# Hybrid layer: four-branch token mixer, cross-attention and feed-forward block

A Trainium2 kernel in Tile, and a series of changes to it. Each change is traced through the code, then its result is given.

The kernel takes 512 tokens of width 1024 through a mixer with four branches (differential attention `a`, forget-gated attention `f`, a 31-tap convolution with layer norm `c`, a 3-tap gated convolution `d`), then cross-attention over 256 memory rows and a feed-forward block of width 2816. Matmul operands are split into F32R high and low parts, and `mm3` adds three products in PSUM. The main job loop emits the weight blocks, and `Background` interleaves generator tasks such as `a_task`, `f_task` and `conv_norm_task` between them, which fixes the code order. Tiles share few slots per tag ("e" three, "qk", "y8" and "y8b" two), and PSUM is eight banks, two each for "mm", "av", "sc" and "tr". Tile tracks reads and writes, adds the waits, and hands out the slots of a tag in code order.

## The inputs

The reference program's inputs, by name, type and shape:

~~~text
x: float32 [1, 512, 1024]
mem: float32 [1, 256, 1024]
norm_mix_pre: float32 [1, 1024]
norm_mix_post: float32 [1, 1024]
w_in: float32 [1, 1024, 5640]
b_fgt: float32 [1, 8]
lam_q1: float32 [1, 64]
lam_k1: float32 [1, 64]
lam_q2: float32 [1, 64]
lam_k2: float32 [1, 64]
diff_norm: float32 [1, 128]
b_glu: float32 [1, 1024]
conv_dw: float32 [1, 31, 512]
conv_dw_b: float32 [1, 512]
conv_ln_g: float32 [1, 512]
conv_ln_b: float32 [1, 512]
sc_w: float32 [1, 3, 512]
w_branch: float32 [1, 4, 512, 1024]
w_gate: float32 [1, 1024, 4096]
b_gate: float32 [1, 4096]
w_out: float32 [1, 1024, 1024]
norm_x_pre: float32 [1, 1024]
norm_x_post: float32 [1, 1024]
norm_mem: float32 [1, 1024]
w_xq: float32 [1, 1024, 512]
w_xkv: float32 [1, 1024, 1024]
w_xo: float32 [1, 512, 1024]
norm_ffn_pre: float32 [1, 1024]
norm_ffn_post: float32 [1, 1024]
w_up: float32 [1, 1024, 5632]
ffn_dw: float32 [1, 3, 5632]
ffn_dw_b: float32 [1, 5632]
w_down: float32 [1, 2816, 1024]
~~~

## The kernel

This version passes the check below. Parts that the changes do not touch are left out, as marked.

~~~python
import math
from collections import deque
from contextlib import ExitStack
from types import SimpleNamespace
import concourse.bass as bass
import concourse.tile as tile
from concourse import mybir
from concourse._compat import with_exitstack
F32 = mybir.dt.float32
F32R = mybir.dt.float32r
AF = mybir.ActivationFunctionType
ALU = mybir.AluOpType
AX = mybir.AxisListType
PSUM = bass.MemoryType.PSUM
DRAM = bass.MemoryType.DRAM
P = 128
S = 512
D = 1024
NT = S // P
NK = D // P
BR = 512
HD = 64
MEM = 256
DFF = 2816
NF = DFF // P
EPS = 1e-6
WB = 2 * 520
LINE = 256
HALF_SHIFT = 16
BIG = -float(2.0 ** 100)
LAMBDA_INIT = 0.8 - 0.6 * math.exp(-0.3 * 0)
O_AQ, O_AK, O_AV, O_FQ, O_FK, O_FV, O_FG = 0, 512, 1024, 1536, 2048, 2560, 3072
O_CA, O_CG, O_SX, O_SB, O_SC = 3080, 3592, 4104, 4616, 5128
class Background:
    def __init__(self, rate, width):
        self.queue, self.rate, self.width = [], rate, width
        self.clock = self.last = self.credit = 0.0
    def add(self, gen, name):
        self.queue.append([name, gen, 0.0])
    def step(self, task):
        try:
            cost, wait = next(task[1])
# ... lines 43 to 47 left out
    def tick(self):
        self.credit = min(self.credit + (self.clock - self.last) * self.rate, 4.0)
        self.last = self.clock
        for task in list(self.queue[:self.width]):
            while self.credit > 0 and task in self.queue and task[2] <= self.clock:
                self.credit -= self.step(task)
    def drain(self, name):
        while any(t[0] == name for t in self.queue):
            for task in [t for t in self.queue if t[0] == name][:self.width]:
                self.step(task)
@with_exitstack
def hybrid_layer(ctx: ExitStack, tc: tile.TileContext, a: dict, out: bass.AP):
    nc = tc.nc
    V, A, G, PE, SP = nc.vector, nc.scalar, nc.gpsimd, nc.tensor, nc.sync
    gp = ctx.enter_context(tc.tile_pool(name="g", bufs=1))
    psum = ctx.enter_context(tc.tile_pool(name="ps", bufs=4, space=PSUM))
    dram = ctx.enter_context(tc.tile_pool(name="dr", bufs=1, space=DRAM))
    turn_of = SimpleNamespace(n=0, shared=True)
    def bank(tag=None):
        if tag is None:
            turn_of.n += 1
            tag = "av" if turn_of.shared and turn_of.n % 2 else "mm"
        return psum.tile([P, 512], F32, tag=tag, name=f"ps_{tag}", bufs=2)
    def share(shared):
        return None, None, lambda: vars(turn_of).update(n=1, shared=shared)
# ... lines 73 to 76 left out
    ident = gp.tile([P, P], F32, name="ident")
# ... lines 78 to 80 left out
    nhalf = gp.tile([P, 8], F32, name="nhalf")
# ... lines 82 to 84 left out
    small = {n: gp.tile([P, k], F32, name=n) for n, k in (("lam", 1), ("bfg", 8), ("s_dn", 1))}
    ht_tiles = [gp.tile([P, NK, S], F32R, tag=n, name=n) for n in ("hth", "htl")]
    w_tiles, w_used = {}, {"wh": 0, "wl": 0}
    def space(pool, name, n):
        if n:
            pool.tile([P, n // 4], F32, name=name)
    for i in range(8):
        n = ("wh", "wl")[i % 2]
        w_tiles[n, i // 2] = gp.tile([P, WB], F32R, tag=f"{n}{i // 2}", name=n)
        if i == 0:
            small.update((n, gp.tile([P, k], F32, name=n)) for n, k in (("s_b_gate", 32), ("s_b_glu", 8), ("s_ln_g", 4)))
        elif i < 6:
            n = ("fz_raw", "fz", "fe", "fu", "fd")[i - 1]
            small[n] = gp.tile([P, NT * 8], F32, name=n)
# ... lines 99 to 101 left out
    small.update((n, gp.tile([P, k], F32, name=n)) for n, k in (("cq", NT * 8), ("s_ln_b", 4)))
    space(gp, "gap7", 160)
    def weights_tile(kind):
        i = w_used[kind]
        w_used[kind] += 1
        return w_tiles.pop((kind, i), None) or gp.tile([P, WB], F32R, tag=f"{kind}{i % 4}", name=kind)
    def split(ps, hi, lo, scale=None):
        if scale is None:
            A.copy(hi, ps)
            V.tensor_tensor(lo, ps, hi.bitcast(F32), ALU.subtract)
        else:
            A.activation(hi, ps, AF.Copy if isinstance(scale, float) else AF.Identity, scale=scale)
            V.scalar_tensor_tensor(lo, ps, scale, hi.bitcast(F32), ALU.mult, ALU.subtract)
    def same(ins):
        return ins
    def load_raw(src, shape, order=same, more=False):
# ... lines 118 to 124 left out
        else:
            raw = gp.tile([P, WB], F32, tag="wr", name="wr", bufs=2)
        t = raw[:, :n]
        order(SP.dma_start(t.rearrange("p (k c) -> p k c", k=shape[1]) if len(shape) == 3 else t, src))
        return raw, shape
    def split_weights(raw, shape, low=V, order=same, shift=0):
        n = int(math.prod(shape[1:]))
        hi, lo = weights_tile("wh"), weights_tile("wl")
        names = "k c" if len(shape) == 3 else "c"
        form = f"p ({names}) -> p {names}"
        def view(t):
            return t.rearrange(form, k=shape[1]) if len(shape) == 3 else t
# ... lines 137 to 139 left out
        return view(hi), view(lo)
    def load_weights(src, shape, low=V, order=same, shift=0, more=False):
        return split_weights(*load_raw(src, shape, more=more), low, order, shift)
    def cols(w, c0, n=P, k0=0, nk=NK):
        return w[k0 * P:(k0 + nk) * P, c0:c0 + n].rearrange("(k p) c -> p k c", p=P), [P, nk, n]
# ... lines 145 to 167 left out
    def matmul(ps, lhs, rhs, start, stop):
        PE.matmul(ps, lhs, rhs, start=start, stop=stop)
        bg.clock += max(int(math.prod(rhs.shape[1:])), 256) * 0.00042
    def transpose(ps, x, n=P):
        PE.transpose(ps, x, ident[:n, :n])
        bg.clock += 0.107
    def mm3(ps, w_hi, w_lo, x_hi, x_lo, first, last):
        matmul(ps, w_hi, x_hi, first, False)
        matmul(ps, w_hi, x_lo, False, False)
        matmul(ps, w_lo, x_hi, False, last)
    def channel_major(ps, w, act, sl=slice(0, S)):
        hi, lo = w
        nk = hi.shape[1]
        for k in range(nk):
            mm3(ps[:, sl], hi[:, k, :], lo[:, k, :], act[0][:, k, sl], act[1][:, k, sl], k == 0, k == nk - 1)
            if k == 3 < nk - 1:
                bg.tick()
# ... lines 185 to 192 left out
    def rstd_of(pool, parts, n=1):
        m = pool.tile([P, n], F32, tag="st_m", name="st_m", bufs=4)
        r = pool.tile([P, n], F32, tag="st_r", name="st_r", bufs=4)
        G.tensor_tensor(m, parts[0], eps[:, :n], ALU.add)
        for part in parts[1:]:
            G.tensor_tensor(m, m, part, ALU.add)
        G.tensor_tensor(r, m, nhalf[:, :n], ALU.pow)
        return r
    def normed(pool, x_t, gain, y_t, ends=None):
        ms = pool.tile([P, 1], F32, tag="st_s", name="st_s", bufs=4)
# ... lines 203 to 218 left out
    def new_ht():
        if ht_tiles:
            return ht_tiles.pop(0), ht_tiles.pop(0)
        return (gp.tile([P, NK, S], F32R, tag="hth", name="hth"),
                gp.tile([P, NK, S], F32R, tag="htl", name="htl"))
    ht = new_ht()
    tc.swap_default_side()
    m1 = tc.tile_pool(name="m1", bufs=1)
    m1p = m1.__enter__()
    tc.swap_default_side()
    m2 = tc.tile_pool(name="m2", bufs=1)
    m2p = m2.__enter__()
    m2b = tc.tile_pool(name="m2b", bufs=1)
    m2bp = m2b.__enter__()
    def e4(dtype=F32):
        return m1p.tile([P, 2, S], dtype, tag="e", name="e", bufs=3)
    keep = tc.keep_in_program_order
    def first_cols(c0, k0):
        return cols(w_in, c0, 2 * P, k0, 4)
    def blocks4(t):
        return t.rearrange("p a (b c) -> p (a b) c", b=2)
    gain_src = m2bp.tile([1, D], F32, tag="y8b", name="gain_src", bufs=2)
    keep(A.dma_start(gain_src, a["norm_mix_pre"]))
    gain_row = m1p.tile([P, D], F32, tag="pth", name="gain_row", bufs=2)
    keep(G.memset(gain_row[:, 512:], 0.0))
    ones = m1p.tile([P, P], F32, tag="fbias", name="ones", bufs=2)
# ... lines 245 to 250 left out
    xs = m1p.tile([P, NT, D], F32, tag="v", name="xs")
# ... lines 252 to 255 left out
    mask_a = gp.tile([P, S], F32, name="mask_a")
# ... lines 257 to 277 left out
    for i, plan in enumerate(plans):
        r_t = m1p.tile([P, P], F32, tag="fbias" if i == 2 else "ck", name=f"rows{i}", bufs=2)
# ... lines 280 to 287 left out
    def busy(n):
        keep(PE.matmul(glu[0][:, :n], ones, rest[:, 0, :n], start=True, stop=True))
# ... lines 290 to 294 left out
    for t in range(2):
        y_t = m1p.tile([P, D], F32, tag="ptl", name="nt", bufs=2)
        parts = [m1p.tile([P, 1], F32, tag=f"st_s{i}", name=f"st_s{i}", bufs=2) for i in range(2)]
# ... lines 298 to 306 left out
    wa = [m1p.tile([P, 6 * S], F32R, tag="qk", name="wa", bufs=2)[:, HALF_SHIFT:HALF_SHIFT + 4 * S].rearrange(
# ... lines 308 to 310 left out
    def high_a(i, h):
        keep(A.copy(wa[i][:, h], raw_a[i][:, h]))
    def low_a(i, h):
        keep(G.tensor_tensor(wa[i][:, 2 + h], raw_a[i][:, h], wa[i][:, h].bitcast(F32), ALU.subtract))
    turned = {}
    def gained(t, half):
        sl = slice(half * 512, half * 512 + 512)
        keep(V.scalar_tensor_tensor(y01[t][:, sl], xs[:, t, sl], r01[t], gain[half], ALU.mult, ALU.mult))
    def turn(t, half):
        ps = turned[t, half] = bank("av" if half else "tr")
        for k in range(4):
            keep(PE.transpose(ps[:, k * P:(k + 1) * P], y01[t][:, (half * 4 + k) * P:(half * 4 + k + 1) * P], ident))
    def place(t, half, i):
        return ht[i][:, half * 4:half * 4 + 4, t * P:(t + 1) * P]
    def high(t, half):
        keep(A.copy(place(t, half, 0), turned[t, half].rearrange("p (k c) -> p k c", k=4)))
    def low(t, half):
        keep(V.tensor_tensor(place(t, half, 1), turned[t, half].rearrange("p (k c) -> p k c", k=4),
                             place(t, half, 0).bitcast(F32), ALU.subtract))
    def first_half(i, p, w, banks):
        for k in range(4):
            for c in range(2):
                keep(PE.matmul(banks[c][:, :S // 2], w[p == 1][:, k, c * P:(c + 1) * P],
                               ht[p == 2][:, i * 4 + k, :S // 2],
                               start=(i, p, k) == (0, 0, 0), stop=(i, p, k) == (1, 2, 3)))
# ... lines 336 to 368 left out
    for i in range(2):
        for p in range(3):
            first_half(i, p, w_g[i], glu[2:])
            if p == 2 - 2 * i:
                with tc.issue_after(casts[-1].ins):
                    y_t = normed(m1p, xs[:, 2 + i], gain, m1p.tile([P, D], F32, tag="ptl", name="nt", bufs=2))
                to_channels(y_t, ht, 2 + i)
    def pc(name, j=0, n=1):
        i, base = where[name]
        return par[i][:, base + j:base + j + n]
    def to_columns():
        for i, (r_t, n) in enumerate(rows):
            ps = bank("tr")
            transpose(ps[:, :n], r_t[:n, :], n)
            t = gp.tile([P, P], F32, name=f"par{i}")
            V.tensor_copy(t[:, :n], ps[:, :n])
            par.append(t)
    def scaled(name, n, factor):
        t = small[f"s_{name}"]
        V.tensor_scalar(t, pc(name, 0, n), factor, None, ALU.mult)
        return t
# ... lines 390 to 398 left out
    class Sums:
        def __init__(self, w, pairs, tile, queue, name):
            self.w, self.tile, self.queue, self.held = w, tile, queue, {}
            self.pairs, self.dram = pairs, dram.tile([pairs * P, 2 * D], F32, name=name)
        def load(self, q):
            if q < self.pairs:
                self.held[q] = [self.tile() for _ in range(2)]
                for i, x in enumerate(self.held[q]):
                    self.queue.dma_start(x, self.w[(2 * q + i) * P:(2 * q + i + 1) * P, :])
        def add(self, q):
            (b11, b12), (b21, b22) = ((x[:, :S], x[:, S:]) for x in self.held[q])
            V.tensor_tensor(b22, b22, b12, ALU.subtract)
            V.tensor_tensor(b12, b12, b11, ALU.subtract)
            V.tensor_tensor(b11, b22, b11, ALU.add)
            V.tensor_tensor(b21, b21, b11, ALU.subtract)
        def store(self, q):
            for i, x in enumerate(self.held.pop(q)):
                self.queue.dma_start(self.dram[q * P:(q + 1) * P, i * D:(i + 1) * D], x)
        def parts(self, phase, job, q):
            rows = [slice((2 * q + i) * P, (2 * q + i + 1) * P) for i in range(2)]
            t2, t1, n4, t3 = (self.dram[q * P:(q + 1) * P, i * S:(i + 1) * S] for i in range(4))
            return {(0, 0): (self.w[rows[0], :S], t2), (0, 1): (t1, t3), (1, 0): (self.w[rows[1], :],),
                    (1, 1): (n4,)}[phase, job]
    def load_parts(raw, parts):
        c = 0
        for x in parts:
            SP.dma_start(raw[:, c:c + x.shape[1]], x)
            c += x.shape[1]
    def activation_sums(x, z, eng):
        eng.tensor_tensor(x[:, 2], x[:, 1], z[:, 1], ALU.add)
        eng.tensor_tensor(x[:, 3], x[:, 0], x[:, 1], ALU.subtract)
        eng.tensor_tensor(x[:, 1], x[:, 2], x[:, 0], ALU.subtract)
        eng.tensor_tensor(z[:, 2], z[:, 0], x[:, 1], ALU.subtract)
    SEVEN = {(0, 0): (("M1", 0), ("M6", 1)), (0, 1): (("M5", 2), ("M7", 3)),
             (1, 0): (("M2", 0), ("M3", 2)), (1, 1): (("M4", 1),)}
    def seven_banks(phase):
        names = (("M2", "sc"), ("M3", "tr"), ("M4", "mm")) if phase else (("M1", "sc"), ("M6", "tr"), ("M5", "mm"),
                                                                         ("M7", "av"))
        return {name: [bank(tag) for _ in range(2)] for name, tag in names}
    def y8(dtype=F32R):
        return m2p.tile([P, 4, S], dtype, tag="y8", name="y8", bufs=2)
    def y8b():
        return m2bp.tile([P, 4, S], F32R, tag="y8b", name="y8b", bufs=2)
    acc = [m2p.tile([P, S], F32, tag=f"acc{m}", name=f"acc{m}") for m in range(NK)]
    y = {}
    def taps(dst, src, w, n):
        for k in range(n - 1):
            s = n - 1 - k
            ins = V.scalar_tensor_tensor(dst[:, s:], src[:, :S - s], w(k), dst[:, s:], ALU.mult, ALU.add)
        return ins
# ... lines 449 to 476 left out
                def body(hi, lo, j=j, part=part):
                    ps = bank()
                    channel_major(ps, (hi, lo), ht)
                    done(j, part, ps)
                yield *cols(w_in, (O_CG if part else O_CA) + j * P), body, V, keep if j == 2 else same
    def lam_task():
        keep(G.dma_start(bfg, a["b_fgt"][0].partition_broadcast(P)))
        e = e4()
        vec = e[:, 0, :6 * HD].rearrange("p (i c) -> p i c", i=6)
        for i in range(2):
# ... lines 487 to 489 left out
        prods = e[:, 1, 0:2]
        V.tensor_reduce(prods, vec[:, 4:6], AX.X, ALU.add)
        A.activation(prods, prods, AF.Exp)
        V.tensor_tensor(lam, prods[:, 0:1], prods[:, 1:2], ALU.subtract)
        V.tensor_scalar(lam, lam, LAMBDA_INIT, None, ALU.add)
        yield 0.5, 0.0
    conv_ends = []
    def conv_task(j):
        n = 31
        dst, src = conv_y[:, j], conv_u[:, j]
        with tc.issue_after(conv_ends[j - 2]) if j > 1 else ExitStack():
            V.tensor_scalar(dst, src, pc("conv_dw", 30 * 4 + j), pc("conv_b", j), ALU.mult, ALU.add)
        yield 0.5, 0.0
        for k in range(n - 1):
            s = n - 1 - k
            ins = V.scalar_tensor_tensor(dst[:, s:], src[:, :S - s], pc("conv_dw", k * 4 + j), dst[:, s:],
                                         ALU.mult, ALU.add)
            if k == n - 2:
                conv_ends.append(ins.ins)
            yield 0.66, 0.0
    def conv_norm_task():
        xn = m1p.tile([P, 5, S], F32, tag="qk", name="xn", bufs=2)
        yield 0.0, 2.0
        for t in range(NT):
            ps = bank("tr")
            for j in range(4):
                transpose(ps[:, j * P:(j + 1) * P], conv_y[:, j, t * P:(t + 1) * P])
            st = m1p.tile([P, 6], F32, tag="bn6", name="bn6", bufs=2)
            mv = m1p.tile([P, 2], F32, tag="bn2", name="bn2", bufs=2)
            V.bn_stats(st, ps)
            V.bn_aggr(mv, st)
            r = rstd_of(m1p, [mv[:, 1:2]])
            V.tensor_scalar(xn[:, t], ps, mv[:, 0:1], r, ALU.subtract, ALU.mult)
            yield 1.7, 2.0
        while "d" in y:
            yield 0.0, 2.0
        yield 0.0, 2.0
        y["c"] = (y8(), y8())
        for j in range(4):
            ps = bank("tr")
            for t in range(NT):
                transpose(ps[:, t * P:(t + 1) * P], xn[:, t, j * P:(j + 1) * P])
            e = e4()
            A.activation(e[:, 0], ps, AF.Identity, bias=pc("ln_b", j), scale=pc("ln_g", j))
            A.activation(e[:, 1], ps, AF.Tanh, bias=half["ln_b"][:, j:j + 1], scale=half["ln_g"][:, j:j + 1])
            V.scalar_tensor_tensor(e[:, 0], e[:, 1], 1.0, e[:, 0], ALU.add, ALU.mult)
            split(e[:, 0], y["c"][0][:, j], y["c"][1][:, j], 0.5)
            yield 1.4, 1.0
    def d_jobs():
        y["d"] = (y8b(), y8b())
        for j in range(4):
            st = {}
            def body_x(hi, lo, st=st):
                ps = bank()
                channel_major(ps, (hi, lo), ht)
                st["e"] = e4()
                A.copy(st["e"][:, 0], ps)
            def body_c(hi, lo, j=j, st=st):
                ps = bank()
                channel_major(ps, (hi, lo), ht)
                e = st["e"]
                V.tensor_tensor(e[:, 0], ps, e[:, 0], ALU.mult)
                V.tensor_scalar(e[:, 1], e[:, 0], pc("sc_w", 8 + j), None, ALU.mult)
                taps(e[:, 1], e[:, 0], lambda k: pc("sc_w", k * 4 + j), 3)
            def body_b(hi, lo, j=j, st=st):
                ps = bank()
                channel_major(ps, (hi, lo), ht)
                e = st["e"]
                V.tensor_tensor(e[:, 1], ps, e[:, 1], ALU.mult)
                split(e[:, 1], y["d"][0][:, j], y["d"][1][:, j])
            yield *cols(w_in, O_SX + j * P), body_x
            yield *cols(w_in, O_SC + j * P), body_c
            yield *cols(w_in, O_SB + j * P), body_b
    def v_jobs(c0, dst):
        st = {}
        for kb in range(4):
            def body(hi, lo, kb=kb):
                if kb == 0:
                    st["ps"] = [bank() for _ in range(NT)]
                if kb == 3:
                    v = m1p.tile([P, 2, NT, BR], F32R, tag="v", name="v")
                    dst.append((v[:, 0], v[:, 1]))
                for t in range(NT):
                    sl = slice(t * P, (t + 1) * P)
                    for k in range(2):
# ... lines 575 to 577 left out
                    if kb == 3:
                        split(st["ps"][t], dst[0][0][:, t], dst[0][1][:, t])
            yield *cols(w_in, c0, BR, kb * 2, 2), body
    def qk_jobs(cq, ck, j, then):
        st = {}
        rows = (slice(0, HD), slice(HD, P))
        def body_q(hi, lo):
            qk = st["qk"] = m1p.tile([P, 6, S], F32R, tag="qk", name="qk", bufs=2)
            for c, r in enumerate(rows):
                G.memset(qk[rows[1 - c], 4 + c].bitcast(F32), 0.0)
            ps = bank()
            channel_major(ps, (hi, lo), ht)
            for c, r in enumerate(rows):
                A.copy(qk[r, c], ps[r])
                V.tensor_tensor(qk[rows[1 - c], c], ps[r], qk[r, c].bitcast(F32), ALU.subtract)
        def body_k(hi, lo):
            qk = st["qk"]
            ps = bank()
            channel_major(ps, (hi, lo), ht)
            for c, r in enumerate(rows):
                A.copy(qk[r, 2 + c], ps[r])
                A.copy(qk[rows[1 - c], 2 + c], ps[r])
                V.tensor_tensor(qk[r, 4 + c], ps[r], qk[r, 2 + c].bitcast(F32), ALU.subtract)
            then(qk)
        yield *cols(w_in, cq + j * P), body_q
        yield *cols(w_in, ck + j * P), body_k
    def scores(ps, qk, c, q0, w):
        q = slice(q0, q0 + P)
        matmul(ps[:, :w], qk[:, c, q], qk[:, 2 + c, :w], True, False)
        matmul(ps[:, :w], qk[:, c, q], qk[:, 4 + c, :w], False, True)
    def to_keys_major(e, n, pt_h, pt_l, local):
        ps = bank("tr")
        for kt in range(n):
            transpose(ps[:, kt * P:(kt + 1) * P], e[:, kt * P:(kt + 1) * P])
        sl = slice(local * P, (local + 1) * P)
        split(ps[:, :n * P].rearrange("p (k c) -> p k c", k=n), pt_h[:, :n, sl], pt_l[:, :n, sl])
    def values(ps, terms, pt, half):
        n = 2 * half + 2
        for kt in range(n):
            q0 = P if kt == n - 1 else 0
            passes = terms(kt)
            for i, (v, p) in enumerate(passes):
                matmul(ps[:, half * 256 + q0:half * 256 + 256], v, pt[p][:, kt, q0:256],
                       kt == 0 and i == 0, kt == n - 1 and i == len(passes) - 1)
    def pt_tiles():
        return (m1p.tile([P, 4, 256], F32R, tag="pth", name="pth", bufs=2),
                m1p.tile([P, 4, 256], F32R, tag="ptl", name="ptl", bufs=2))
    def a_task(h, qk, v):
        es, pt, av = {}, None, None
        for step in range(6):
            if step in (3, 5):
                if av is None:
                    av = bank("av")
                vh, vl = (x[:, :, h * P:(h + 1) * P] for x in v[0])
                values(av, lambda kt: ((vh[:, kt], 0), (vh[:, kt], 1), (vl[:, kt], 0)), pt, step // 2 - 1)
            cost = 0.0
            if 1 <= step <= 4:
                if step in (1, 3):
                    pt = pt_tiles()
                to_keys_major(es.pop(step - 1)[:, 0], step, pt[0], pt[1], (step - 1) % 2)
                cost += 0.1 + 0.15 * step
            if step < 4:
                qt, w = step, (step + 1) * P
                e = es[qt] = e4()
                st = m1p.tile([P, 8], F32, tag="st8", name="st8", bufs=4)
                for c in range(2):
                    ps = bank("sc")
                    scores(ps, qk, c, qt * P, w)
                    V.tensor_tensor_reduce(e[:, c, :w], ps[:, :w], mask_a[:, S - w:], scale=1.0,
                                           scalar=-3.0e38, op0=ALU.add, op1=ALU.max,
                                           accum_out=st[:, c:c + 1])
                V.tensor_scalar(st[:, 2:4], st[:, 0:2], -HD ** -0.5, None, ALU.mult)
                for c in range(2):
                    A.activation(e[:, c, :w], e[:, c, :w], AF.Exp, bias=st[:, 2 + c:3 + c],
                                 scale=HD ** -0.5, accum_out=st[:, 4 + c:5 + c])
                V.reciprocal(st[:, 6:8], st[:, 4:6])
                V.tensor_scalar(st[:, 7:8], st[:, 7:8], lam, None, ALU.mult)
                A.activation(e[:, 1, :w], e[:, 1, :w], AF.Copy, scale=st[:, 7:8])
                V.scalar_tensor_tensor(e[:, 0, :w], e[:, 0, :w], st[:, 6:7], e[:, 1, :w], ALU.mult,
                                       ALU.subtract)
                cost += 0.6 + 0.0035 * w
            if step == 5:
                e, sq = e4(), e4(F32R)
                if "a" not in y:
                    y["a"] = (y8b(), y8b())
                G.memset(y["a"][0][:, h, :P].bitcast(F32), 1.0)
                A.activation(e[:, 0], av, AF.Square, scale=1.0 / math.sqrt(P))
                A.copy(sq[:, 0], e[:, 0])
                V.tensor_tensor(sq[:, 1], e[:, 0], sq[:, 0].bitcast(F32), ALU.subtract)
            yield cost, 3.5
        ps = bank("sc")
        for i in range(2):
            matmul(ps, y["a"][0][:, h, :P], sq[:, i], i == 0, i == 1)
        A.activation(e[:, 0], ps, AF.Identity, bias=eps[:, :1])
        G.tensor_tensor(e[:, 0], e[:, 0], nhalf[:, :1].to_broadcast([P, S]), ALU.pow)
        yield 0.8, 3.5
        V.scalar_tensor_tensor(e[:, 1], av, half["dn"], e[:, 0], ALU.mult, ALU.mult)
        split(e[:, 1], y["a"][0][:, h], y["a"][1][:, h])
        yield 2.0, 0.0
    crows = dram.tile([8, S], F32, name="crows")
    cq = small["cq"].rearrange("p (t h) -> p t h", t=NT)
    def vf_jobs(dst):
        ps, held = {}, []
        groups = ((0, 256), (256, 520))
        def products(kb, tokens):
            hi, lo = held[kb]
            for t in tokens:
                sl = slice(t * P, (t + 1) * P)
                for k in range(2):
                    kk = kb * 2 + k
                    for g, (c0, c1) in enumerate(groups):
                        mm3(ps[t, g][:, :c1 - c0], ht[0][:, kk, sl], ht[1][:, kk, sl], hi[:, k, c0:c1],
                            lo[:, k, c0:c1], kk == 0, kk == NK - 1)
        def done(t):
            for g in range(2):
                hs = slice(4 * g, 4 * g + 4)
                split(ps[t, g][:, :256].rearrange("p (h c) -> p h c", h=4), dst[0][:, t, hs, 0], dst[0][:, t, hs, 1])
            V.tensor_copy(dst[1][:, t], ps[t, 1][:, 256:264])
        for kb in range(4):
            def body(hi, lo, kb=kb):
                held.append((hi, lo))
                if kb == 0:
                    dst.append(m1p.tile([P, NT, 8, 2, HD], F32R, tag="v", name="v"))
                    dst.append(small["fz_raw"].rearrange("p (t h) -> p t h", t=NT))
                    ps.update({(t, g): bank(("mm", "av")[g]) for t in range(2) for g in range(2)})
                products(kb, (0, 1))
                if kb < 3:
                    return
                done(0)
                done(1)
                bg.tick()
                ps.update({(t, g): bank(("mm", "av")[g]) for t in range(2, 4) for g in range(2)})
                for b in range(4):
                    products(b, (2, 3))
                    bg.tick()
                done(2)
                done(3)
                forget_gates(dst[1])
            yield *cols(w_in, O_FV, BR + 8, kb * 2, 2), body
    def forget_gates(z_raw):
        def tmp(n):
            return small[n].rearrange("p (t h) -> p t h", t=NT)
# ... lines 720 to 727 left out
        V.tensor_scalar(d, u, -1.0, None, ALU.add)
        V.tensor_tensor(d, e, d, ALU.subtract)
        V.reciprocal(u, u)
        V.tensor_tensor(d, d, u, ALU.mult)
        V.tensor_tensor(z, z, d, ALU.subtract)
        row = e4()
        rz = e4()
        G.memset(rz[:8, 1], 1.0)
        pz = bank("sc")
        for kt in range(NT):
            transpose(pz[:8, kt * P:(kt + 1) * P], z[:, kt])
        A.mul(rz[:8, 0], pz[:8, :], HD ** 0.5)
        V.tensor_tensor_scan(row[:8, 0], rz[:8, 1], rz[:8, 0], 0.0, ALU.mult, ALU.add)
        G.dma_start(crows, row[:8, 0])
        pq = bank("tr")
        for t in range(NT):
            transpose(pq[:, t * 8:(t + 1) * 8], row[:8, 0, t * P:(t + 1) * P], 8)
        V.tensor_copy(cq, pq[:, :NT * 8].rearrange("p (t c) -> p t c", t=NT))
    f_steps = {-1: 6}
    def f_task(p, qk, v):
        f_steps[p] = 0
        while f_steps[p - 1] < 4:
            yield 0.0, 0.5
        ck = []
        for j in range(2):
            t = m1p.tile([P, S], F32, tag="ck", name="ck", bufs=2)
            G.dma_start(t, crows[2 * p + j:2 * p + j + 1, :].rearrange("a s -> (a s)").partition_broadcast(P))
            ck.append(t)
        yield 0.0, 2.0
        es, pts, av = {}, None, None
        for step in range(6):
            if step in (3, 5):
                if av is None:
                    av = [bank("av"), bank("av")]
                for j in range(2):
                    hl = v[0][:, :, 2 * p + j]
                    values(av[j], lambda kt: ((hl[:, kt], 0), (hl[:, kt], 1)), pts[j], step // 2 - 1)
            while step == 1 and f_steps[p - 1] < 6:
                yield 0.0, 0.5
            f_steps[p] = step + 1
            cost = 0.0
            if 1 <= step <= 4:
                if step in (1, 3):
                    pts = [pt_tiles() for _ in range(2)]
                e = es.pop(step - 1)
                for j in range(2):
                    to_keys_major(e[:, j], step, pts[j][0], pts[j][1], (step - 1) % 2)
                cost += 0.1 + 0.3 * step
            if step < 4:
                qt, w = step, (step + 1) * P
                e = es[qt] = e4()
                st = m1p.tile([P, 8], F32, tag="st8", name="st8", bufs=4)
                for j in range(2):
                    head = 2 * p + j
                    bias = m1p.tile([P, S], F32, tag="fbias", name="fbias", bufs=2)
                    G.tensor_scalar(bias[:, :w], ck[j][:, :w], -1.0, cq[:, qt, head:head + 1],
                                    ALU.mult, ALU.add)
                    G.affine_select(out=bias[:, w - P:w], in_=bias[:, w - P:w], pattern=[[-1, P]],
                                    compare_op=ALU.is_ge, fill=BIG, base=0, channel_multiplier=1)
                    ps = bank("sc")
                    scores(ps, qk, j, qt * P, w)
                    V.tensor_tensor_reduce(e[:, j, :w], ps[:, :w], bias[:, :w], scale=1.0,
                                           scalar=-3.0e38, op0=ALU.add, op1=ALU.max,
                                           accum_out=st[:, j:j + 1])
                V.tensor_scalar(st[:, 2:4], st[:, 0:2], -HD ** -0.5, None, ALU.mult)
                for j in range(2):
                    A.activation(e[:, j, :w], e[:, j, :w], AF.Exp, bias=st[:, 2 + j:3 + j],
                                 scale=HD ** -0.5, accum_out=st[:, 4 + j:5 + j])
                V.reciprocal(st[:, 6:8], st[:, 4:6])
                for j in range(2):
                    V.tensor_scalar(e[:, j, :w], e[:, j, :w], st[:, 6 + j:7 + j], None, ALU.mult)
                cost += 0.6 + 0.0038 * w
            yield cost, 4.5
        if "f" not in y:
            y["f"] = (y8(), y8())
        e = e4()
        for j in range(2):
            A.copy(e[0:HD, j], av[j][HD:P])
            V.tensor_tensor(e[j * HD:(j + 1) * HD, 0], av[j][0:HD], e[0:HD, j], ALU.add)
        split(e[:, 0], y["f"][0][:, p], y["f"][1][:, p])
        yield 1.8, 0.0
    first_branch = 3
    def gate_blocks(n, key, dst=lambda m: acc[m], last=None):
        for m0 in range(0, NK, 2):
            st = {}
            def body_g(hi, lo, m, st=st):
                ps = bank()
                channel_major(ps, (hi, lo), ht)
                e = m2p.tile([P, S], F32, tag="ge", name="ge", bufs=2)
                A.activation(e, ps, AF.Tanh, bias=half["gate"][:, n * 8 + m:n * 8 + m + 1], scale=0.5)
                st[m] = e
            def body_b(hi, lo, m0=m0, st=st):
# ... lines 820 to 836 left out
    def then(f):
        return None, None, f
    def kv_blocks(p):
        return qk_jobs(O_FQ, O_FK, p, lambda qk: bg.add(f_task(p, qk, vf), "f"))
    def mixer_jobs():
# ... lines 842 to 845 left out
        wide = m1p.tile([P, NT, D], F32, tag="v", name="wide")
# ... lines 847 to 879 left out
    def new_pool(name, right):
        if right:
            tc.swap_default_side()
        pool = tc.tile_pool(name=name, bufs=1, reuse_waits="tile")
# ... lines 884 to 887 left out
    def close(pool):
        pool.__exit__(None, None, None)
    def stage(tag, name):
        return ns.xm.tile([P, D], F32, tag=tag, name=name)
    def open_last_branch():
# ... lines 893 to 895 left out
        ns.mt = (ns.xm.tile([P, NK, MEM], F32R, tag="mth", name="mth"),
                 ns.xm.tile([P, NK, MEM], F32R, tag="mtl", name="mtl"))
        ns.kx = (ns.xm.tile([P, 4, MEM], F32R, name="kxh"), ns.xm.tile([P, 4, MEM], F32R, name="kxl"))
# ... lines 899 to 907 left out
    def mix_tile(tag, n, dtype=F32):
        return ns.mixp.tile([P, n, S // 2], dtype, tag=tag, name="mix")
    def mix_place(m):
        if m % 2 == 0:
            q = m // 2
            ns.mix[q] = (ns.mix_a.pop(0) if ns.mix_a else mix_tile(f"qa{q % 2}", 4)), ns.mix_b[:, 3 * q:3 * q + 3]
        return ns.mix[m // 2][m % 2][:, 0:2].rearrange("p a b -> p (a b)")
    def mix_done(m):
        if m % 2:
            activation_sums(*ns.mix[m // 2], V)
            mix_split(0, m // 2)
    def mix_split(phase, q):
        x = ns.mix[q][phase]
        n = x.shape[1]
        hi, lo = (t[:, :n] for t in ([mix_tile(f"m{i}{q}", 4, F32R) for i in range(2)] if phase else ns.mix_hl[q]))
        split(x, hi, lo, 0.5)
        ns.mix_parts[phase, q] = hi, lo
# ... lines 925 to 936 left out
            def body(hi, lo, h=h):
                ps = bank()
                channel_major(ps, (hi, lo), ns.mt, slice(0, MEM))
                split(ps[:, :MEM], ns.kx[0][:, h], ns.kx[1][:, h])
            yield *cols(w_xkv, h * P), body, V, same, HALF_SHIFT, True
    def vx_jobs():
        st = {}
        for kb in range(4):
            def body(hi, lo, kb=kb):
                if kb == 0:
                    st["ps"] = [bank() for _ in range(2)]
                for t in range(2):
# ... lines 949 to 953 left out
                    if kb == 3:
                        if t == 0:
                            ns.vx = (ns.work.tile([P, 2, BR], F32R, tag="mix_u", name="vxh"),
                                     ns.xm.tile([P, 2, BR], F32R, tag="s2", name="vxl"))
# ... lines 958 to 966 left out
    def half_norm(ps, gain, dst, i):
        sl = slice(i * 512, (i + 1) * 512)
        ms = ns.work.tile([P, 1], F32, tag=f"pm{i}", name=f"pm{i}", bufs=4)
        junk = ns.work.tile([P, 512], F32, tag="junk", name="junk", bufs=2)
# ... lines 971 to 973 left out
    def norm_task(t, ms, scaled, src, gain, act):
# ... lines 975 to 980 left out
        y_t = normed(ns.work, ns.out[t], [gain], ns.work.tile([P, D], F32, tag="nt", name="nt", bufs=2), ns.normed)
# ... lines 982 to 984 left out
    def load_x(t):
        if t < NT:
            ns.x[t] = ns.work.tile([P, D], F32, tag="xin", name="xin", bufs=2)
            G.dma_start(ns.x[t], x_d[t * P:(t + 1) * P, :])
    def open_mix_out():
# ... lines 990 to 992 left out
        ns.out = [resp.tile([P, D], F32, name=f"res{t}") for t in range(NT)]
        ns.work_, ns.work = new_pool("work", False)
        ns.mix_u = ns.work.tile([P, 2, S], F32, tag="mix_u", name="mix_u")
        ns.wide = gp.tile([P, NK // 2, D], F32, tag="hth", name="wide")
# ... lines 997 to 1002 left out
    def mix_out_jobs():
# ... lines 1004 to 1009 left out
        def load(n):
            while len(raws) < min(n, len(jobs)):
                phase, q, job = jobs[len(raws)]
                if ns.wide is None:
                    raw = gp.tile([P, WB], F32, tag="wr", name="wr", bufs=2)[:, :D]
# ... lines 1015 to 1019 left out
        def weights(n):
            phase, q, job = jobs[n]
            load(n + 1 if ns.wide is None else n + 3)
            hi, lo = weights_tile("wh")[:, :D], weights_tile("wl")[:, :D]
            split(raws[n], hi, lo)
            return [(hi[:, c], lo[:, c]) for c in cuts],
        def products(n, ws, name=None, tokens=range(2)):
            phase, q, job = jobs[n]
            todo = [(m, a, q, w) for (m, a), w in zip(SEVEN[phase, job], ws)]
# ... lines 1029 to 1036 left out
        def place(t, i):
            return ns.out[t][:, cuts[i]]
        def square(t, i, x):
            ms[t, i] = ns.work.tile([P, 1], F32, tag=f"pm{i}", name=f"pm{i}", bufs=4)
            junk = ns.work.tile([P, 512], F32, tag="junk", name="junk", bufs=2)
            A.activation(junk, x, AF.Square, scale=1.0 / math.sqrt(D), accum_out=ms[t, i])
            if t < 2:
                V.tensor_tensor(place(t, i), x, ns.post[:, cuts[i]], ALU.mult)
# ... lines 1045 to 1090 left out
    def open_cross():
        close(ns.mix_)
        ns.xp_, ns.xp = new_pool("xp", True)
        ns.xq = (ns.xp.tile([P, 4, S], F32R, name="xqh"), ns.xp.tile([P, 4, S], F32R, name="xql"))
        ns.pt = {}
        ns.xp_gap = True
    def cross_task(h, half):
# ... lines 1098 to 1103 left out
        st = ns.xp.tile([P, 8], F32, tag="st8", name="st8", bufs=4)
        e = ns.xp.tile([P, 2, MEM], F32, tag="xe", name="xe", bufs=5)
# ... lines 1106 to 1120 left out
        pt = tuple(ns.xp.tile([P, 2, 2 * P], F32R, tag=n, name=n, bufs=4) for n in ("pth", "ptl"))
# ... lines 1122 to 1161 left out
    def open_cross_out():
        ns.ox = (ns.xm.tile([P, 4, S], F32R, tag="mth", name="oxh"),
                 ns.xm.tile([P, 4, S], F32R, tag="mtl", name="oxl"))
# ... lines 1165 to 1168 left out
    def cross_out_jobs():
        held = []
        for b in range(4):
            def body(hi, lo, b=b):
# ... lines 1173 to 1175 left out
                for t in range(NT):
# ... lines 1177 to 1179 left out
                    ms, o = [], ns.work.tile([P, D], F32, tag="xin", name="o", bufs=2)
# ... lines 1181 to 1191 left out
    def open_ffn():
# ... lines 1193 to 1198 left out
        ns.quart = [(ns.fp.tile([P, 4, S // 2], F32, tag=f"qa{q}", name="qa"),
                     ns.fp.tile([P, 3, S // 2], F32, tag=f"qb{q}", name="qb")) for q in range(NF // 2)]
        ns.post = ns.fp.tile([P, D], F32, name="g_ffn")
        G.dma_start(ns.post, a["norm_ffn_post"][0].partition_broadcast(P))
    def up_jobs():
        st, held = {}, []
        def done(j, i, ps):
            if i == 0:
                st[j] = ns.fp.tile([P, 2, S], F32, tag="c", name="c", bufs=2)
# ... lines 1208 to 1210 left out
            if i == 1:
                th = ns.fp.tile([P, S], F32, tag="th", name="th")
# ... lines 1213 to 1219 left out
        for n in range(2 * NF):
            def body(hi, lo, n=n):
# ... lines 1222 to 1236 left out
                if n == 3:
# ... lines 1238 to 1241 left out
                    ns.sums = Sums(w_down, NF // 2, lambda: ns.fp.tile([P, D], F32, tag="dw", name="wp", bufs=4), A,
# ... lines 1243 to 1246 left out
    def down_jobs():
# ... lines 1248 to 1250 left out
        def load(n):
            while len(raws) < min(n, 2 * len(order)):
                (phase, q), job = order[len(raws) // 2], len(raws) % 2
                raw = ns.fp.tile([P, D], F32, tag="dw", name="dw", bufs=4)
                load_parts(raw, ns.sums.parts(phase, job, q))
                raws.append(raw)
        def split_to(hi, lo, x):
            A.copy(hi, x)
            V.tensor_tensor(lo, x, hi.bitcast(F32), ALU.subtract)
        def activations(phase, q):
            if (phase, q) == (0, 0):
                hi, lo = (gp.tile([P, WB], F32R, tag="wr", name="wr", bufs=2) for _ in range(2))
            elif (phase, q) == (1, pairs - 1):
                hi, lo = (ns.fp.tile([P, D], F32R, tag=f"qa{i}", name="a3") for i in range(2))
# ... lines 1265 to 1275 left out
        def weights(phase, q, job):
# ... lines 1277 to 1281 left out
            if (phase, job) == (1, 1):
                both = ns.fp.tile([P, D], F32R, tag=f"qa{q}", name="n4")
# ... lines 1284 to 1286 left out
            if (phase, q) == (1, pairs - 1):
                hi, lo = (ns.fp.tile([P, D], F32R, tag="dw", name="dwr", bufs=4) for _ in range(2))
# ... lines 1289 to 1291 left out
            return [(hi[:, i * half:(i + 1) * half], lo[:, i * half:(i + 1) * half]) for i in range(2)],
        def step(name, t, q, a, w, phase, cut=slice(0, S), ps=None):
            hi, lo = parts[phase, q]
            sl = slice(t * P, (t + 1) * P)
            first = 0 if ps is None else pairs - hold
            ps = banks[name][t] if ps is None else ps
            mm3(ps[:, cut], hi[:, a, sl], lo[:, a, sl], *(x[:, cut] for x in w), q == first, q == pairs - 1)
        def pair_tile(tag):
            return ns.fp.tile([P, 2, S], F32, tag=tag, name="o", bufs=2)
        def square(x, i, pieces=1):
            n, ms = S // pieces, []
            for c in range(pieces):
                ms.append(ns.fp.tile([P, 1], F32, tag=f"pm{i}", name=f"pm{i}", bufs=4))
                A.activation(ns.fp.tile([P, S], F32, tag="th", name="junk")[:, :n], x[:, c * n:(c + 1) * n], AF.Square,
# ... lines 1306 to 1309 left out
        def middle(job):
            if job == 0:
                m1 = gp.tile([P, WB], F32, tag="wr", name="wr", bufs=2)
# ... lines 1313 to 1320 left out
            z7 = parts["z7"] = ns.fp.tile([P, 2, S], F32, name="z7")
# ... lines 1322 to 1346 left out
        def ends():
# ... lines 1348 to 1364 left out
            spare = [ns.fp.tile([P, D], F32, tag="dw", name="o", bufs=4) for _ in range(2)]
            spare.append(gp.tile([P, WB], F32, tag="wr", name="wr", bufs=2)[:, :D])
            with tc.manual_schedule(engines={e.engine for e in (PE, V, A, G)}):
                for name, t, i, x in (("M4", 0, 0, z7), ("M4", 1, 0, z7), ("M2", 0, 0, m1), ("M3", 0, 1, u),
# ... lines 1369 to 1373 left out
                    r = result(token, i, whole(name, t, x[:, t], pieces), o, pieces)
                    if waiting and (name, t) != ("M2", 1):
                        deque(waiting, 0)
                        waiting = None
# ... lines 1378 to 1415 left out
_INS = ['x', 'mem', 'norm_mix_pre', 'norm_mix_post', 'w_in', 'b_fgt', 'lam_q1', 'lam_k1', 'lam_q2', 'lam_k2',
# ... lines 1417 to 1419 left out
def kernel(**inputs):
# ... lines 1421 to 1427 left out
    for name in _INS:
        v = _np.ascontiguousarray(inputs[name])
        arrays[f"in_{name}"] = v
        args[name] = nc.dram_tensor(f"in_{name}", v.shape, _mybir.dt.from_np(v.dtype), kind="ExternalInput").ap()
    out = nc.dram_tensor("out_0", (1, S, D), _mybir.dt.float32, kind="ExternalOutput").ap()
# ... lines 1433 to 1437 left out
~~~

## The check

Each version is built for the chip and then run in the instruction-level simulator with its race detector on. The run must end, and the outputs must be finite and agree with the reference within bounds. A version can fail by a data race (a PSUM bank conflict among them), a semaphore race, a deadlock, NaN or inf, wrong values, a read of memory that it has not written, or a refusal by the build. The simulator fills memory that was never written with NaN and refuses most reads of bytes that still belong to an earlier tile. Tile gives a tile its slot at its first write; tiles of one tag take their slots in the order in which the code first writes them, while other ready work may be reordered; a deadlock over slots is found when the kernel is built.

## Change 1, to the kernel above

This one passes the check and is taken as given; some later changes start from it.

~~~diff
--- before.py
+++ after.py
@@ -509,29 +509,39 @@
             yield 0.66, 0.0
     def conv_norm_task():
         xn = m1p.tile([P, 5, S], F32, tag="qk", name="xn", bufs=2)
+        tok, chan = (dram.tile([S, S], F32, name=n) for n in ("conv_tok", "conv_chan"))
+        def turn(rows, squares, src):
+            for i in range(4):
+                V.transpose(squares[:, i], src[:, i])
+                yield 0.65, 0.0
+            form = rows.rearrange("(b r) (j a c) -> a r j b c", r=32, a=4, c=32)
+            for a in range(4):
+                SP.dma_start(form[a], squares[a * 32:a * 32 + 32].rearrange("r j (b c) -> r j b c", c=32))
+            yield 0.0, 4.0
+            for i in range(4):
+                SP.dma_start(xn[:, i], rows[i * P:(i + 1) * P, :])
+            yield 0.0, 5.0
         yield 0.0, 2.0
+        while len(conv_ends) < 4:
+            yield 0.0, 0.5
+        yield from turn(tok, conv_u, conv_y)
         for t in range(NT):
-            ps = bank("tr")
-            for j in range(4):
-                transpose(ps[:, j * P:(j + 1) * P], conv_y[:, j, t * P:(t + 1) * P])
             st = m1p.tile([P, 6], F32, tag="bn6", name="bn6", bufs=2)
             mv = m1p.tile([P, 2], F32, tag="bn2", name="bn2", bufs=2)
-            V.bn_stats(st, ps)
+            V.bn_stats(st, xn[:, t])
             V.bn_aggr(mv, st)
             r = rstd_of(m1p, [mv[:, 1:2]])
-            V.tensor_scalar(xn[:, t], ps, mv[:, 0:1], r, ALU.subtract, ALU.mult)
-            yield 1.7, 2.0
+            V.tensor_scalar(xn[:, t], xn[:, t], mv[:, 0:1], r, ALU.subtract, ALU.mult)
+            yield 1.5, 0.0
+        yield from turn(chan, conv_y, xn)
         while "d" in y:
             yield 0.0, 2.0
         yield 0.0, 2.0
         y["c"] = (y8(), y8())
         for j in range(4):
-            ps = bank("tr")
-            for t in range(NT):
-                transpose(ps[:, t * P:(t + 1) * P], xn[:, t, j * P:(j + 1) * P])
             e = e4()
-            A.activation(e[:, 0], ps, AF.Identity, bias=pc("ln_b", j), scale=pc("ln_g", j))
-            A.activation(e[:, 1], ps, AF.Tanh, bias=half["ln_b"][:, j:j + 1], scale=half["ln_g"][:, j:j + 1])
+            A.activation(e[:, 0], xn[:, j], AF.Identity, bias=pc("ln_b", j), scale=pc("ln_g", j))
+            A.activation(e[:, 1], xn[:, j], AF.Tanh, bias=half["ln_b"][:, j:j + 1], scale=half["ln_g"][:, j:j + 1])
             V.scalar_tensor_tensor(e[:, 0], e[:, 1], 1.0, e[:, 0], ALU.add, ALU.mult)
             split(e[:, 0], y["c"][0][:, j], y["c"][1][:, j], 0.5)
             yield 1.4, 1.0
@@ -657,23 +667,27 @@
                                        ALU.subtract)
                 cost += 0.6 + 0.0035 * w
             if step == 5:
-                e, sq = e4(), e4(F32R)
-                if "a" not in y:
-                    y["a"] = (y8b(), y8b())
-                G.memset(y["a"][0][:, h, :P].bitcast(F32), 1.0)
-                A.activation(e[:, 0], av, AF.Square, scale=1.0 / math.sqrt(P))
-                A.copy(sq[:, 0], e[:, 0])
-                V.tensor_tensor(sq[:, 1], e[:, 0], sq[:, 0].bitcast(F32), ALU.subtract)
+                e = e4()
+                A.copy(e[:, 0], av)
             yield cost, 3.5
-        ps = bank("sc")
-        for i in range(2):
-            matmul(ps, y["a"][0][:, h, :P], sq[:, i], i == 0, i == 1)
-        A.activation(e[:, 0], ps, AF.Identity, bias=eps[:, :1])
-        G.tensor_tensor(e[:, 0], e[:, 0], nhalf[:, :1].to_broadcast([P, S]), ALU.pow)
-        yield 0.8, 3.5
-        V.scalar_tensor_tensor(e[:, 1], av, half["dn"], e[:, 0], ALU.mult, ALU.mult)
-        split(e[:, 1], y["a"][0][:, h], y["a"][1][:, h])
-        yield 2.0, 0.0
+        ps = bank("tr")
+        for t in range(NT):
+            transpose(ps[:, t * P:(t + 1) * P], e[:, 0, t * P:(t + 1) * P])
+        A.activation(e[:, 1], ps, AF.Square, scale=1.0 / math.sqrt(P))
+        ms = m1p.tile([P, NT], F32, tag="ms4", name="ms4", bufs=2)
+        V.tensor_reduce(ms, e[:, 1].rearrange("p (t c) -> p t c", t=NT), AX.X, ALU.add)
+        r = rstd_of(m1p, [ms], NT)
+        V.tensor_tensor(e[:, 0].rearrange("p (t c) -> p t c", t=NT),
+                        ps.rearrange("p (t c) -> p t c", t=NT),
+                        r.unsqueeze(2).to_broadcast([P, NT, P]), ALU.mult)
+        yield 1.5, 3.5
+        ps2 = bank("tr")
+        for t in range(NT):
+            transpose(ps2[:, t * P:(t + 1) * P], e[:, 0, t * P:(t + 1) * P])
+        if "a" not in y:
+            y["a"] = (y8b(), y8b())
+        split(ps2, y["a"][0][:, h], y["a"][1][:, h], half["dn"])
+        yield 0.6, 0.0
     crows = dram.tile([8, S], F32, name="crows")
     cq = small["cq"].rearrange("p (t h) -> p t h", t=NT)
     def vf_jobs(dst):
~~~

## Change 2, on top of change 1

~~~diff
--- before.py
+++ after.py
@@ -524,24 +524,45 @@
         yield 0.0, 2.0
         while len(conv_ends) < 4:
             yield 0.0, 0.5
-        yield from turn(tok, conv_u, conv_y)
+        sq = conv_u.rearrange("p j c -> p (j c)").rearrange("p (b t j c) -> p j t b c", b=4, t=NT, j=4)
+        for j in range(4):
+            V.transpose(sq[:, j], conv_y[:, j].rearrange("p (t b c) -> p t b c", t=NT, b=4))
+            yield 0.65, 0.0
+        G.dma_start(tok, conv_u.rearrange("p j c -> p (j c)"))
+        yield 0.0, 4.0
+        form = tok.rearrange("(a r) (b x) -> b r a x", r=32, b=4)
+        for b in range(4):
+            G.dma_start(xn[b * 32:b * 32 + 32, :4], form[b])
+        yield 0.0, 5.0
+        tokens = xn[:, :4].rearrange("p a (t x) -> p t a x", t=NT)
+        sq = conv_y.rearrange("p j c -> p (j c)").rearrange("p (a j t c) -> p t a j c", a=4, j=4, t=NT)
         for t in range(NT):
             st = m1p.tile([P, 6], F32, tag="bn6", name="bn6", bufs=2)
             mv = m1p.tile([P, 2], F32, tag="bn2", name="bn2", bufs=2)
-            V.bn_stats(st, xn[:, t])
+            V.bn_stats(st, tokens[:, t])
             V.bn_aggr(mv, st)
             r = rstd_of(m1p, [mv[:, 1:2]])
-            V.tensor_scalar(xn[:, t], xn[:, t], mv[:, 0:1], r, ALU.subtract, ALU.mult)
+            V.tensor_scalar(tokens[:, t], tokens[:, t], mv[:, 0:1], r, ALU.subtract, ALU.mult)
             yield 1.5, 0.0
-        yield from turn(chan, conv_y, xn)
+        for t in range(NT):
+            V.transpose(sq[:, t], tokens[:, t].rearrange("p a (j c) -> p a j c", j=4))
+            yield 0.65, 0.0
+        G.dma_start(chan, conv_y.rearrange("p j c -> p (j c)"))
+        yield 0.0, 4.0
+        form = chan.rearrange("(b r) (a x) -> a r b x", r=32, a=4)
+        for a_ in range(4):
+            G.dma_start(xn[a_ * 32:a_ * 32 + 32, :4], form[a_])
+        yield 0.0, 5.0
+        turned_y = xn[:, :4].rearrange("p b (j t c) -> p j t b c", j=4, t=NT)
         while "d" in y:
             yield 0.0, 2.0
         yield 0.0, 2.0
         y["c"] = (y8(), y8())
         for j in range(4):
             e = e4()
-            A.activation(e[:, 0], xn[:, j], AF.Identity, bias=pc("ln_b", j), scale=pc("ln_g", j))
-            A.activation(e[:, 1], xn[:, j], AF.Tanh, bias=half["ln_b"][:, j:j + 1], scale=half["ln_g"][:, j:j + 1])
+            one, two = (e[:, i].rearrange("p (t b c) -> p t b c", t=NT, b=4) for i in range(2))
+            A.activation(one, turned_y[:, j], AF.Identity, bias=pc("ln_b", j), scale=pc("ln_g", j))
+            A.activation(two, turned_y[:, j], AF.Tanh, bias=half["ln_b"][:, j:j + 1], scale=half["ln_g"][:, j:j + 1])
             V.scalar_tensor_tensor(e[:, 0], e[:, 1], 1.0, e[:, 0], ALU.add, ALU.mult)
             split(e[:, 0], y["c"][0][:, j], y["c"][1][:, j], 0.5)
             yield 1.4, 1.0
@@ -588,6 +609,7 @@
                     if kb == 3:
                         split(st["ps"][t], dst[0][0][:, t], dst[0][1][:, t])
             yield *cols(w_in, c0, BR, kb * 2, 2), body
+    query_ends = {}
     def qk_jobs(cq, ck, j, then):
         st = {}
         rows = (slice(0, HD), slice(HD, P))
@@ -599,7 +621,8 @@
             channel_major(ps, (hi, lo), ht)
             for c, r in enumerate(rows):
                 A.copy(qk[r, c], ps[r])
-                V.tensor_tensor(qk[rows[1 - c], c], ps[r], qk[r, c].bitcast(F32), ALU.subtract)
+                low = V.tensor_tensor(qk[rows[1 - c], c], ps[r], qk[r, c].bitcast(F32), ALU.subtract)
+            query_ends[cq, j] = low.ins
         def body_k(hi, lo):
             qk = st["qk"]
             ps = bank()
@@ -768,6 +791,8 @@
             G.dma_start(t, crows[2 * p + j:2 * p + j + 1, :].rearrange("a s -> (a s)").partition_broadcast(P))
             ck.append(t)
         yield 0.0, 2.0
+        while p == 0 and (O_FQ, 1) not in query_ends:
+            yield 0.0, 0.5
         es, pts, av = {}, None, None
         for step in range(6):
             if step in (3, 5):
@@ -800,9 +825,10 @@
                                     compare_op=ALU.is_ge, fill=BIG, base=0, channel_multiplier=1)
                     ps = bank("sc")
                     scores(ps, qk, j, qt * P, w)
-                    V.tensor_tensor_reduce(e[:, j, :w], ps[:, :w], bias[:, :w], scale=1.0,
-                                           scalar=-3.0e38, op0=ALU.add, op1=ALU.max,
-                                           accum_out=st[:, j:j + 1])
+                    with tc.issue_after(query_ends[O_FQ, 1]) if p + step == 0 else ExitStack():
+                        V.tensor_tensor_reduce(e[:, j, :w], ps[:, :w], bias[:, :w], scale=1.0,
+                                               scalar=-3.0e38, op0=ALU.add, op1=ALU.max,
+                                               accum_out=st[:, j:j + 1])
                 V.tensor_scalar(st[:, 2:4], st[:, 0:2], -HD ** -0.5, None, ALU.mult)
                 for j in range(2):
                     A.activation(e[:, j, :w], e[:, j, :w], AF.Exp, bias=st[:, 2 + j:3 + j],
~~~

The conv turns now write square-transposed blocks as whole rows to `tok` and `chan` on the GPSIMD queue, and the first score reduction of `f_task` is issued after pair 1's query split. Two things are to be checked: whether the shapes of `tok` and `chan` agree with the copies and `form` views that use them, and whether `query_ends[O_FQ, 1]` can be reached without waiting on `f_task` 0.

`conv_u.rearrange("p j c -> p (j c)")` is [128, 2048], but `tok` and `chan` stay `dram.tile([S, S], F32, name=n)`, [512, 512]. Both hold 262,144 elements, so the copy is complete: partition p fills rows 4p to 4p + 3. `form = tok.rearrange("(a r) (b x) -> b r a x", r=32, b=4)` then has a = 16 and x = 128, where `xn[b * 32:b * 32 + 32, :4]` has 4 and 512; each side has 65,536 elements.

Take b = 0, r = 1. `form[0]` reads `tok` row 1, which is partition 0 of `conv_u` from element 512. `sq` lays a row out as (b t j c), so this is block b = 1: token 32. `tokens` takes it for token 1. Place 128t + 32b + r receives token 128b + 32(r mod 4) + 8t + floor(r / 4). `chan` permutes channels by the same rule, so channel 32 meets the `pc("ln_g", j)` of channel 1.

`query_ends[O_FQ, 1]` is set by pair 1's `body_q`, which reads nothing of `f_task` 0, and the `while` line holds the lookup until then. `y["c"]` carries finite values of wrong tokens and channels.

Verdict: it gives wrong values.

Result: the version gave wrong values.

~~~text
output 0 (1, 512, 1024): relative error 5.118e-01 (under 2e-2 is asked for); farthest at (0, 101, 968): 2.634681224822998 for -3.2162516117095947
~~~

## Change 3, on top of change 1

~~~diff
--- before.py
+++ after.py
@@ -509,39 +509,29 @@
             yield 0.66, 0.0
     def conv_norm_task():
         xn = m1p.tile([P, 5, S], F32, tag="qk", name="xn", bufs=2)
-        tok, chan = (dram.tile([S, S], F32, name=n) for n in ("conv_tok", "conv_chan"))
-        def turn(rows, squares, src):
-            for i in range(4):
-                V.transpose(squares[:, i], src[:, i])
-                yield 0.65, 0.0
-            form = rows.rearrange("(b r) (j a c) -> a r j b c", r=32, a=4, c=32)
-            for a in range(4):
-                SP.dma_start(form[a], squares[a * 32:a * 32 + 32].rearrange("r j (b c) -> r j b c", c=32))
-            yield 0.0, 4.0
-            for i in range(4):
-                SP.dma_start(xn[:, i], rows[i * P:(i + 1) * P, :])
-            yield 0.0, 5.0
         yield 0.0, 2.0
-        while len(conv_ends) < 4:
-            yield 0.0, 0.5
-        yield from turn(tok, conv_u, conv_y)
         for t in range(NT):
+            ps = bank("tr")
+            for j in range(4):
+                transpose(ps[:, j * P:(j + 1) * P], conv_y[:, j, t * P:(t + 1) * P])
             st = m1p.tile([P, 6], F32, tag="bn6", name="bn6", bufs=2)
             mv = m1p.tile([P, 2], F32, tag="bn2", name="bn2", bufs=2)
-            V.bn_stats(st, xn[:, t])
+            V.bn_stats(st, ps)
             V.bn_aggr(mv, st)
             r = rstd_of(m1p, [mv[:, 1:2]])
-            V.tensor_scalar(xn[:, t], xn[:, t], mv[:, 0:1], r, ALU.subtract, ALU.mult)
-            yield 1.5, 0.0
-        yield from turn(chan, conv_y, xn)
+            V.tensor_scalar(xn[:, t], ps, mv[:, 0:1], r, ALU.subtract, ALU.mult)
+            yield 1.7, 2.0
         while "d" in y:
             yield 0.0, 2.0
         yield 0.0, 2.0
         y["c"] = (y8(), y8())
         for j in range(4):
+            ps = bank("tr")
+            for t in range(NT):
+                transpose(ps[:, t * P:(t + 1) * P], xn[:, t, j * P:(j + 1) * P])
             e = e4()
-            A.activation(e[:, 0], xn[:, j], AF.Identity, bias=pc("ln_b", j), scale=pc("ln_g", j))
-            A.activation(e[:, 1], xn[:, j], AF.Tanh, bias=half["ln_b"][:, j:j + 1], scale=half["ln_g"][:, j:j + 1])
+            A.activation(e[:, 0], ps, AF.Identity, bias=pc("ln_b", j), scale=pc("ln_g", j))
+            A.activation(e[:, 1], ps, AF.Tanh, bias=half["ln_b"][:, j:j + 1], scale=half["ln_g"][:, j:j + 1])
             V.scalar_tensor_tensor(e[:, 0], e[:, 1], 1.0, e[:, 0], ALU.add, ALU.mult)
             split(e[:, 0], y["c"][0][:, j], y["c"][1][:, j], 0.5)
             yield 1.4, 1.0
~~~

`conv_norm_task` returns to PE transposes through "tr" banks, while `a_task` keeps its token-major normalisation between two PE transposes. Two things are to be checked: whether `y["a"]`, first written by the final `split`, takes its "y8b" slots in an order free of deadlock, and whether `r` and `half["dn"]` each scale the axis that lies on the partitions where they are applied.

`y["a"] = (y8b(), y8b())` now stands directly before its first writer, the final `split`, with no yield between. "y8b" has two slots, and its other users in the lines printed are `gain_src` and the pair of `d_jobs`. By then `av` was last read by `A.copy(e[:, 0], av)` and `e` by the four transposes into `ps2`. A waiting `split` keeps only `ps2`, one of two "tr" banks. `d_jobs` and `body_g` use `bank()`, which gives "mm" or "av", so the wait holds up neither.

In `values` the stationary operand has 128 channels as columns, and the TensorE page of the Trainium skill gives the product as `lhsT.T @ rhs`; `av` has channels on partitions and tokens in columns. Four transposes put token `t * P` + p on partition p. `V.tensor_reduce` sums 128 squares, each scaled by 1/128, into `ms` [128, 4], so `r` is per token and `r.unsqueeze(2).to_broadcast([P, NT, P])` repeats it over channels. Four more transposes return channels to the partitions, where `half["dn"]`, one value per partition, scales both the high and the low part.

Verdict: it passes the check.

Result: the version passed the check.

## Change 4, to the kernel above

~~~diff
--- before.py
+++ after.py
@@ -509,29 +509,39 @@
             yield 0.66, 0.0
     def conv_norm_task():
         xn = m1p.tile([P, 5, S], F32, tag="qk", name="xn", bufs=2)
+        tok, chan = (dram.tile([S, S], F32, name=n) for n in ("conv_tok", "conv_chan"))
+        def turn(rows, squares, src):
+            for i in range(4):
+                V.transpose(squares[:, i], src[:, i])
+                yield 0.65, 0.0
+            form = rows.rearrange("(b r) (j a c) -> a r j b c", r=32, a=4, c=32)
+            for a in range(4):
+                SP.dma_start(form[a], squares[a * 32:a * 32 + 32].rearrange("r j (b c) -> r j b c", c=32))
+            yield 0.0, 4.0
+            for i in range(4):
+                SP.dma_start(xn[:, i], rows[i * P:(i + 1) * P, :])
+            yield 0.0, 5.0
         yield 0.0, 2.0
+        while len(conv_ends) < 4:
+            yield 0.0, 0.5
+        yield from turn(tok, conv_u, conv_y)
         for t in range(NT):
-            ps = bank("tr")
-            for j in range(4):
-                transpose(ps[:, j * P:(j + 1) * P], conv_y[:, j, t * P:(t + 1) * P])
             st = m1p.tile([P, 6], F32, tag="bn6", name="bn6", bufs=2)
             mv = m1p.tile([P, 2], F32, tag="bn2", name="bn2", bufs=2)
-            V.bn_stats(st, ps)
+            V.bn_stats(st, xn[:, t])
             V.bn_aggr(mv, st)
             r = rstd_of(m1p, [mv[:, 1:2]])
-            V.tensor_scalar(xn[:, t], ps, mv[:, 0:1], r, ALU.subtract, ALU.mult)
-            yield 1.7, 2.0
+            V.tensor_scalar(xn[:, t], xn[:, t], mv[:, 0:1], r, ALU.subtract, ALU.mult)
+            yield 1.5, 0.0
+        yield from turn(chan, conv_y, xn)
         while "d" in y:
             yield 0.0, 2.0
         yield 0.0, 2.0
         y["c"] = (y8(), y8())
         for j in range(4):
-            ps = bank("tr")
-            for t in range(NT):
-                transpose(ps[:, t * P:(t + 1) * P], xn[:, t, j * P:(j + 1) * P])
             e = e4()
-            A.activation(e[:, 0], ps, AF.Identity, bias=pc("ln_b", j), scale=pc("ln_g", j))
-            A.activation(e[:, 1], ps, AF.Tanh, bias=half["ln_b"][:, j:j + 1], scale=half["ln_g"][:, j:j + 1])
+            A.activation(e[:, 0], xn[:, j], AF.Identity, bias=pc("ln_b", j), scale=pc("ln_g", j))
+            A.activation(e[:, 1], xn[:, j], AF.Tanh, bias=half["ln_b"][:, j:j + 1], scale=half["ln_g"][:, j:j + 1])
             V.scalar_tensor_tensor(e[:, 0], e[:, 1], 1.0, e[:, 0], ALU.add, ALU.mult)
             split(e[:, 0], y["c"][0][:, j], y["c"][1][:, j], 0.5)
             yield 1.4, 1.0
~~~

`conv_norm_task` replaces its PE transposes with 32x32 `V.transpose` calls into `conv_u` and `conv_y` and SP round trips through `tok` and `chan`, starting once `conv_ends` holds four entries. Two things are to be checked: whether `form` puts each square at the row and column that the reload into `xn` expects, and whether `xn` gets its "qk" slot without a cycle of waits.

`V.transpose(squares[:, i], src[:, i])` turns each 32x32 block by itself, as the VectorE page of the Trainium skill states. From `conv_y`, partition 32a + r of `conv_u`, plane j, column 32b + c, receives channel 128j + 32a + c of token 32b + r. `form[a]` stores it at row 32b + r, column 128j + 32a + c of `tok`: rows are tokens. The reload puts token 128i + p on partition p of `xn[:, i]`, so `V.bn_stats(st, xn[:, t])` sees 512 channels of one token. On the second trip plane j counts token groups and b channel blocks, so rows of `chan` are channels, and `xn[:, j]` matches `pc("ln_g", j)`.

"qk" has two slots, and `xn` takes one at its first load. The instructions before it are the four transposes and four stores, emitted after `while len(conv_ends) < 4:`; they use no PSUM bank and no "e" tile. A waiting load thus holds nothing that the `scores` matmuls of an earlier `qk` need. Once loaded, `xn` leaves the second slot to the attention pairs, and its normalisation takes no "tr" bank.

Verdict: it passes the check.

Result: the version passed the check.
